# A change to a kernel

A Trainium2 kernel in Tile. Each change is traced through the code before it is run; then its result is given, and at the end why.

## The inputs

From the reference program:

~~~python
D_MODEL = 1024
BATCH = 1
SEQ = 256
DEPTH = 2
HEAD_DIM = 64
HEADS_PER_GROUP = D_MODEL // (2 * HEAD_DIM)
ATTN_GROUPS = ((128, 1), (512, 4), (2048, 16))
N_GROUPS = len(ATTN_GROUPS)
N_ATTN_HEADS = N_GROUPS * HEADS_PER_GROUP
GROUP_WIDTH = HEADS_PER_GROUP * HEAD_DIM
ATTN_OUT = GROUP_WIDTH
BLOCK = 128
REL_BUCKETS = 32
REL_MAX_DIST = 2048
NEG = -1e30
SSM_WIDTH = D_MODEL // 2
SSM_GROUP = 16
SSM_GROUPS = SSM_WIDTH // SSM_GROUP
SSM_STATE = 64
DT_MIN = 1e-3
DT_MAX = 1e-1
D_FF = 2816
QKV_COLS = 3 * N_GROUPS * GROUP_WIDTH
IN_COLS = QKV_COLS + SSM_WIDTH + 2 * D_MODEL
N_MOD = 9
EPS = 1e-6
kernel_name = "hybrid_dilated_attn_s5_macaron_adaln"
_drawn_inputs = setup_inputs
def setup_inputs(seed: int = 0) -> dict:
    key = jax.random.key(seed)
    ks = jax.random.split(key, 26)
    f32 = jnp.float32
    def nrm(k, shape, scale):
        return jax.random.normal(k, shape, f32) * scale
    G, P = SSM_GROUPS, SSM_STATE
    return {
        'x': nrm(ks[0], (BATCH, SEQ, D_MODEL), 1.0),
        'c': nrm(ks[1], (BATCH, D_MODEL), 1.0),
        'w_ada': nrm(ks[2], (DEPTH, D_MODEL, N_MOD * D_MODEL), 0.5 * D_MODEL ** -0.5),
        'b_ada': nrm(ks[3], (DEPTH, N_MOD * D_MODEL), 0.02),
        'norm_ffn1': 1.0 + nrm(ks[4], (DEPTH, D_MODEL), 0.05),
        'w_ffn1_in': nrm(ks[5], (DEPTH, D_MODEL, 2 * D_FF), D_MODEL ** -0.5),
        'w_ffn1_out': nrm(ks[6], (DEPTH, D_FF, D_MODEL), D_FF ** -0.5),
        'norm_mix': 1.0 + nrm(ks[7], (DEPTH, D_MODEL), 0.05),
        'w_in': nrm(ks[8], (DEPTH, D_MODEL, IN_COLS), D_MODEL ** -0.5),
        'rel_bias': nrm(ks[9], (REL_BUCKETS, N_ATTN_HEADS), 0.5),
        'lam_re': -0.5 + nrm(ks[10], (DEPTH, G, P), 0.01),
        'lam_im': jnp.tile(math.pi * jnp.arange(P, dtype=f32), (DEPTH, G, 1)),
        'log_dt': jax.random.uniform(ks[11], (DEPTH, G), f32, math.log(DT_MIN), math.log(DT_MAX)),
        'b_re': nrm(ks[12], (DEPTH, G, P, SSM_GROUP), (2 * SSM_GROUP) ** -0.5),
        'b_im': nrm(ks[13], (DEPTH, G, P, SSM_GROUP), (2 * SSM_GROUP) ** -0.5),
        'c_re': nrm(ks[14], (DEPTH, G, SSM_GROUP, P), SSM_STATE ** -0.5),
        'c_im': nrm(ks[15], (DEPTH, G, SSM_GROUP, P), SSM_STATE ** -0.5),
        'd_skip': nrm(ks[16], (DEPTH, G, SSM_GROUP), 1.0),
        'w_glu': nrm(ks[17], (DEPTH, SSM_WIDTH, 2 * D_MODEL), SSM_WIDTH ** -0.5),
        'w_attn_proj': nrm(ks[18], (DEPTH, ATTN_OUT, D_MODEL), ATTN_OUT ** -0.5),
        'w_out': nrm(ks[19], (DEPTH, D_MODEL, D_MODEL), D_MODEL ** -0.5),
        'norm_ffn2': 1.0 + nrm(ks[20], (DEPTH, D_MODEL), 0.05),
        'w_ffn2_in': nrm(ks[21], (DEPTH, D_MODEL, 2 * D_FF), D_MODEL ** -0.5),
        'w_ffn2_out': nrm(ks[22], (DEPTH, D_FF, D_MODEL), D_FF ** -0.5),
        'final_norm': 1.0 + nrm(ks[23], (D_MODEL,), 0.05),
    }
def setup_inputs(seed=0):
    import zlib
    import numpy as np
    out = dict(_drawn_inputs(seed))
    spreads = {}
    factors = {'b_ada': 2.945,
     'norm_ffn1': 5.343,
     'norm_mix': 7.953,
     'rel_bias': 2.725,
     'lam_re': 64.0,
     'lam_im': 56.288,
     'log_dt': 64.0,
     'b_re': 64.0,
     'b_im': 64.0,
     'c_re': 64.0,
     'c_im': 64.0,
     'norm_ffn2': 5.115}
    for name, (base, spread) in spreads.items():
        noise = np.random.default_rng([zlib.crc32(name.encode()), seed]).standard_normal(out[name].shape)
        drawn = base * np.exp(spread * noise) if base else spread * noise
        out[name] = __import__('jax').numpy.asarray(drawn.astype(out[name].dtype))
    for name, factor in factors.items():
        out[name] = (out[name] * factor).astype(out[name].dtype)
    return out
~~~

## The kernel

This version passes the check below. Parts that the changes do not touch are left out, as marked.

~~~python
import math
from contextlib import ExitStack
import numpy as np
import concourse.bass as bass
import concourse.tile as tile
from concourse import mybir
from concourse._compat import with_exitstack
F32 = mybir.dt.float32
F32R = mybir.dt.float32r
I32 = mybir.dt.int32
AF = mybir.ActivationFunctionType
ALU = mybir.AluOpType
E = mybir.EngineType
PSUM = bass.MemoryType.PSUM
DRAM = bass.MemoryType.DRAM
D = 1024
S = 256
L = 2
DFF = 2816
NH = 8
NG = 3
KC = D // 128
FC = DFF // 128
EPS = 1e-6
NEG = -1e30
GROUPS = ((128, 1), (512, 4), (2048, 16))
BLOCKS = ((0, -1), (0, 0), (1, 0), (2, 0), (0, 1))
NB = len(BLOCKS)
RAW = 4
NHB = 7
M0 = 6
X0 = 12, 19, 31, 37
def spread(nw, na):
    o = []
    for i in range(nw):
        o.append("w")
        o += ["a"] * ((i + 1) * na // nw - i * na // nw)
    return o
ADA_IN = (12, None, 12, 12, None, 4)
ADA_OUT = (2, None, 1, 6, None, 0)
ADA_MIX = (None, 10, None, None, 5, None)
BOOT = 8
OPENING = "awaawwawaaaa"
GPS = 0
MIX0, MIXN = 16, 18
EARLY = 4
SOON = 100
J0 = 2, 0
J2 = 3, 1
NZ = 6
UNITS = 33, 38, 33
def plan_units():
    kinds = []
    for sub in range(3 * L):
        if sub % 3 == 1:
            kinds += ["w"] * MIX0 + spread(MIXN, ADA_MIX[sub]) + ["w"] * (38 - MIX0 - MIXN)
        else:
            n = 6
            if sub == 0:
# ... lines 60 to 62 left out
                n += BOOT // 2
            else:
                kinds += ["w"] * n
            kinds += spread(22 - n, ADA_IN[sub]) + spread(8, ADA_OUT[sub]) + ["w"] * 3
    n = {"w": 0, "a": 0}
    order = []
    for k in kinds:
        order.append((k, n[k]))
        n[k] += 1
    return order, n["w"], n["a"]
def ada_chunks(gi):
    o = [(0, 0), (0, 1)] if gi == 0 else [((gi - 1) // 3, 3 * ((gi - 1) % 3) + 2)]
    if 0 < gi < 3 * L:
        o += [(gi // 3, 3 * (gi % 3)), (gi // 3, 3 * (gi % 3) + 1)]
    return o
def permutation():
    i = np.arange(S)
    return 2 * (i % 128) + i // 128
@with_exitstack
def trunk(ctx, tc, xT, xtok, cv, par, ssmp, cst, emat, tbl, wada, wpk, bmat, cmat, out):
    nc = tc.nc
    V, A, G, T, SY = nc.vector, nc.scalar, nc.gpsimd, nc.tensor, nc.sync
    order, NW, NA = plan_units()
    base = ctx.enter_context(tc.tile_pool(name="base", bufs=1))
    ring = ctx.enter_context(tc.tile_pool(name="ring", bufs=1))
    pp = ctx.enter_context(tc.tile_pool(name="pp", bufs=8, space=PSUM))
    dr = ctx.enter_context(tc.tile_pool(name="dr", bufs=1, space=DRAM))
    tmp = ctx.enter_context(tc.tile_pool(name="tmp", bufs=2))
    def bank(name):
        return pp.tile([128, 512], F32, tag="ps", name=name)
# ... lines 93 to 96 left out
    raw = {}
    halves = {}
    inring = [0]
    for kind, i in order:
        inring.append(inring[-1] + (kind == "a" or i not in whole))
    def pump(lim=len(order)):
        while state["dma"] < lim and inring[state["dma"]] < inring[state["low"]] + RAW:
            kind, i = order[state["dma"]]
            state["dma"] += 1
            if kind == "w" and i in whole:
                t = boot.tile([128, 2048], F32, name=f"wb{i}")
                SY.dma_start(out=t, in_=wpk[i])
                raw[("w", i)] = t
                passed(("w", i))
                continue
            t = ring.tile([128, 2048], F32, tag="raw", bufs=RAW, name="raw")
            SY.dma_start(out=t, in_=(wpk if kind == "w" else wada)[i])
            raw[(kind, i)] = t
    def passed(u):
        state["done"].add(pos[u])
        while state["low"] in state["done"]:
            state["low"] += 1
    def finish(u):
        passed(u)
        pump()
    def take_ada():
        while state["ada"] >= 8 and state["low"] < len(order) and order[state["low"]][0] == "a":
            ada_unit()
    def split_one(low=None):
        if state["split"] == len(parts):
            return
        if low is None:
            low = V
            if state["gps"]:
                low = G
                state["gps"] -= 1
        i = parts[state["split"]]
        u = ("w", i // 2)
        assert u in raw, (u, state["dma"], state["low"], order[state["low"]])
        src = raw[u][:, (i % 2) * 1024:(i % 2) * 1024 + 1024]
        hi = ring.tile([128, 8, 128], F32R, tag="hi", bufs=NHB, name="whi")
        lo = ring.tile([128, 8, 128], F32R, tag="lo", bufs=NHB, name="wlo")
        A.copy(out=hi.rearrange("p a b -> p (a b)"), in_=src)
        low.tensor_sub(out=lo.rearrange("p a b -> p (a b)"), in0=src, in1=hi.rearrange("p a b -> p (a b)"))
        halves[state["split"]] = (hi, lo)
        state["split"] += 1
        if i % 2:
            finish(u)
            del raw[u]
            take_ada()
    def look():
        lim = min(state["half"] + NHB, len(parts))
        while state["split"] < lim and ("w", parts[state["split"]] // 2) in raw:
            split_one()
    def half(ahead=True):
        i = state["half"]
        if ahead:
            look()
        assert i in halves, (i, state["split"], state["dma"], state["low"], order[state["low"]])
        state["half"] += 1
        return halves.pop(i)
    def several(n):
        i = state["half"]
        state["half"] += n
        return [halves.pop(i + j) for j in range(n)]
    cur = [None, 0]
    def wtile():
        if cur[0] is None or cur[1] == 8:
            cur[0], cur[1] = half(), 0
        k = cur[1]
        cur[1] += 1
        return cur[0][0][:, k, :], cur[0][1][:, k, :]
    def mm3(ps, wh, wl, hh, hl, start, stop):
        T.matmul(ps, lhsT=wh, rhs=hl, start=start, stop=False)
        T.matmul(ps, lhsT=wh, rhs=hh, start=False, stop=False)
        T.matmul(ps, lhsT=wl, rhs=hh, start=False, stop=stop)
    cs = base.tile([128, 385], F32, name="cs")
    prm = base.tile([128, 208], F32, name="prm")
    cb = base.tile([128, D], F32, name="cb")
    xt = base.tile([128, KC, S], F32, name="xt")
    xs = [xt[:, k, :] for k in range(KC)]
    prep_ctx = ExitStack()
    prep = prep_ctx.enter_context(tc.tile_pool(name="prep", bufs=1))
    boot_ctx = ExitStack()
    boot = boot_ctx.enter_context(tc.tile_pool(name="boot", bufs=1))
    ssp = prep.tile([128, 96], F32, name="ssp")
    A.dma_start(out=cb[0:1], in_=cv)
    eb = boot.tile([33, NB, 256], F32, name="eb")
    tb = boot.tile([33, 24], F32, name="tb")
    A.dma_start(out=eb, in_=emat)
    A.dma_start(out=tb, in_=tbl)
    xk = boot.tile([128, 2, D], F32, name="xk")
    for t in range(2):
        SY.dma_start(out=xk[:, t], in_=xtok[:, t])
    SY.dma_start(out=cs[:, 0:129], in_=cst[:, 0:129])
    SY.dma_start(out=prm, in_=par)
    SY.dma_start(out=ssp, in_=ssmp)
    pump()
    ident = cs[:, 0:128]
    ones = cs[:, 128:129]
    tvec = cs[:, 129:385]
    norms = [prm[:, 8 * i:8 * i + 8] for i in range(7)]
    bada = [prm[:, 56 + 72 * l:56 + 72 * l + 72] for l in range(L)]
    dskip = prm[:, 200:208]
    one = prep.tile([1, 128], F32, name="one")
    V.memset(one, 1.0)
    cpi = base.tile([128, 2], F32, name="cpi")
    for i, v in enumerate((-0.25, math.pi / 2)):
        V.memset(cpi[:, i:i + 1], v)
    mod = {}
    agrp = {"gi": 0, "c": 0, "m": None}
    def ada_unit(between=None):
        u = ("a", state["ada"])
        state["ada"] += 1
        w = raw.pop(u)
        gi = agrp["gi"]
        if agrp["c"] == 0:
            agrp["m"] = base.tile([128, 24], F32, name="mods", tag="mods", bufs=3)
        m = agrp["m"]
        for j in range(2):
            c = agrp["c"] if gi else 8 * j + agrp["c"] // 2
            wj = w[:, D * j:D * j + D]
            V.tensor_tensor_reduce(out=wj, in0=wj, in1=cb, scale=1.0, scalar=0.0, op0=ALU.mult, op1=ALU.add,
                                   accum_out=m[:, c:c + 1])
            agrp["c"] += 1
            if between is not None and j == 0:
                between()
        finish(u)
        if gi == 0:
            if agrp["c"] == 16:
                agrp["gi"], agrp["c"] = 1, 0
            return m
        chunks = ada_chunks(gi)
        if agrp["c"] == 8 * len(chunks):
            for n, (l, j) in enumerate(chunks):
                V.tensor_add(out=m[:, 8 * n:8 * n + 8], in0=m[:, 8 * n:8 * n + 8], in1=bada[l][:, 8 * j:8 * j + 8])
            mod[gi] = m
            agrp["gi"], agrp["c"] = gi + 1, 0
    def scale_of(sc, norm):
        s = base.tile([128, 8], F32, name="nscale", tag="nscale", bufs=2)
        V.scalar_tensor_tensor(out=s, in0=sc, scalar=1.0, in1=norm, op0=ALU.add, op1=ALU.mult)
        return s
    MU, AD, SU = ALU.mult, ALU.add, ALU.subtract
    def ts(o, i, s1, op0, s2=None, op1=None):
        if op1 is None:
            V.tensor_scalar(out=o, in0=i, scalar1=s1, scalar2=None, op0=op0)
        else:
            V.tensor_scalar(out=o, in0=i, scalar1=s1, scalar2=s2, op0=op0, op1=op1)
    def tt(o, a, b, op):
        V.tensor_tensor(out=o, in0=a, in1=b, op=op)
    def stt(o, a, s, b, op0, op1):
        V.scalar_tensor_tensor(out=o, in0=a, scalar=s, in1=b, op0=op0, op1=op1)
    stat = {}
    def stat_sq(k):
        t = tmp.tile([128, S], F32, name="sq", tag="sqa" if k == 0 else "sh", bufs=1 if k == 0 else 3)
        A.activation(out=t, in_=xs[k], func=AF.Square)
        stat[k] = t
        if k == 0:
            stat["acc"] = t
    def stat_add(k):
        if k > 0:
            V.tensor_tensor(out=stat["acc"], in0=stat["acc"], in1=stat.pop(k), op=ALU.add)
    def soon(fn):
        def run(*args):
            with tc.high_priority(offset=SOON):
                return fn(*args)
        return run
    @soon
    def stat_mm(*more):
        accs = [stat["acc"], *more]
        stat["ps"] = bank("stat")
        for t in range(2):
            for n, acc in enumerate(accs):
                T.matmul(stat["ps"][:, t:t + 1], lhsT=acc[:, 128 * t:128 * t + 128], rhs=ones, start=n == 0,
                         stop=n == len(accs) - 1)
    @soon
    def rstd_start(sums=None):
        ms, mh = (tmp.tile([128, 2], F32, name=n, tag=n, bufs=1) for n in ("ms", "mh"))
        i0 = tmp.tile([128, 2], I32, name="ri", tag="ri", bufs=1)
        ts(ms, stat["ps"][:, 0:2] if sums is None else sums, 1.0 / D, MU, EPS, AD)
        ts(i0, ms.bitcast(I32), -0.5, MU, 1597463007.0, AD)
        ts(mh, ms, -0.5, MU)
        ys = [i0.bitcast(F32)[:, c:c + 1] for c in range(2)]
        for n in range(3):
            tn = [tmp.tile([128, 1], F32, name="rt", tag="rt", bufs=4) for c in range(2)]
            yn = [tmp.tile([128, 1], F32, name="rn", tag="rn", bufs=4) for c in range(2)]
# ... lines 283 to 289 left out
    def rstd_spread(ys):
        ps = bank("rstd")
        for t in range(2):
            T.matmul(ps[:, 128 * t:128 * t + 128], lhsT=ys[t].to_broadcast([128, 128]), rhs=ident,
                     start=True, stop=True)
        return ps[:, :S]
    def split_act(src, hi, lo):
        A.copy(out=hi, in_=src)
        V.tensor_sub(out=lo, in0=src, in1=hi)
    def h_tiles(r, scale, shift, hh, hl):
        def first(k):
            t = tmp.tile([128, S], F32, name="hn", tag="sh", bufs=3)
            if k % 2:
                stt(t, xs[k], scale[:, k:k + 1], r, MU, MU)
            else:
                tt(t, xs[k], r, MU)
            return t
        t = first(0)
        for k in range(KC):
            hh.append(base.tile([128, S], F32R, name=f"hh{k}", tag=f"hh{k}"))
            hl.append(base.tile([128, S], F32R, name=f"hl{k}", tag=f"hl{k}"))
            b = shift[:, k:k + 1]
            if k % 2:
                A.activation(out=hh[k], in_=t, func=AF.Identity, bias=b)
            else:
                A.activation(out=t, in_=t, func=AF.Identity, scale=scale[:, k:k + 1], bias=b)
                A.copy(out=hh[k], in_=t)
            n = first(k + 1) if k + 1 < KC else None
            if k % 2:
                stt(hl[k], t, b, hh[k], AD, SU)
            else:
                tt(hl[k], t, hh[k], SU)
            t = n
            yield
    @soon
    def add_to_x(k, ps, gate):
        V.scalar_tensor_tensor(out=xs[k], in0=ps, scalar=gate[:, k:k + 1], in1=xs[k], op0=ALU.mult, op1=ALU.add)
    NLT = L * 16
    def small(name, n=NLT, dt=F32):
        return base.tile([128, n], dt, name=name)
    MAGIC = 12582912.0
    LN2H = float(np.float32(0.693359375))
    LN2L = math.log(2.0) - 0.693359375
    def gts(o, i, s1, op0, s2=None, op1=None):
        if op1 is None:
            G.tensor_scalar(out=o, in0=i, scalar1=s1, scalar2=None, op0=op0)
        else:
            G.tensor_scalar(out=o, in0=i, scalar1=s1, scalar2=s2, op0=op0, op1=op1)
    def gtt(o, a, b, op):
        G.tensor_tensor(out=o, in0=a, in1=b, op=op)
    def gstt(o, a, s, b, op0, op1):
        t = base.tile([128, NLT], F32, name="gst", tag="gst", bufs=2)
        gts(t, a, s, op0)
        gtt(o, t, b, op1)
    def emit_exp(o, x, pool):
        n = NLT
        k = pool.tile([128, n], F32, name="e0", tag="e0")
        r = pool.tile([128, n], F32, name="e1", tag="e1")
        p = pool.tile([128, n], F32, name="e2", tag="e2")
        ki = pool.tile([128, n], I32, name="e3", tag="e3")
        k2 = pool.tile([128, n], F32, name="e4", tag="e4")
# ... lines 351 to 371 left out
    def ssm_params(pool):
        lre, lim, ldt = ssp[:, 0:32], ssp[:, 32:64], ssp[:, 64:96]
        def tl(nm):
            return pool.tile([128, NLT], F32, name=nm, tag=nm)
# ... lines 376 to 387 left out
        def trunc(v, bits):
            m, e = math.frexp(v)
            return math.ldexp(math.floor(m * 2 ** bits) / 2 ** bits, e)
# ... lines 391 to 434 left out
    wd = dr.tile([NH, NB, 256], F32, name="wd")
    tabd = [[dr.tile([128, 2, S], F32, name=f"tab{l}_{s}") for s in range(16)] for l in range(L)]
    def table_side(l, pool):
        def turns(s):
            c = 16 * l + s
            p = pool.tile([128, S], F32, name="tp", tag="tp", bufs=3)
            q = pool.tile([128, S], F32, name="tq", tag="tq", bufs=2)
            b = pool.tile([128, S], F32, name="tr", tag="tr", bufs=1)
            A.activation(out=p, in_=tvec, func=AF.Copy, scale=fhi[:, c:c + 1])
            A.activation(out=q, in_=tvec, func=AF.Copy, scale=flo[:, c:c + 1])
            gts(b, p, -0.125, AD, MAGIC, AD)
            gts(b, b, MAGIC, SU)
            gtt(p, p, b, SU)
            gtt(p, p, q, AD)
            return p
        ns = {}
        for s in range(18):
# ... lines 452 to 454 left out
            if s >= 2:
                n = ns.pop(s - 2)
                tab = pool.tile([128, 2, S], F32, name="tb", tag="tb", bufs=2)
# ... lines 458 to 462 left out
    def gate_of(sub):
        g = base.tile([128, 8], F32, name="gate", tag="gate", bufs=2)
        ts(g, mod[sub + 1][:, 0:8], 0.5, MU)
        return g
    def pre_of(sub):
        m = mod[sub]
        return scale_of(m[:, 16:24], norms[sub]), m[:, 8:16]
    def make_next(sub, pool):
        if sub == 3 * L:
            return None
        scale, shift = pre_of(sub)
        z = pool.tile([128, KC, 2, S + 2], F32R, name="z")
        sh2 = shift.unsqueeze(2).to_broadcast([128, KC, 2])
        A.copy(out=z[:, :, 0, S:S + 2], in_=sh2)
        tt(z[:, :, 1, S:S + 2], sh2, z[:, :, 0, S:S + 2], SU)
        return scale, shift, z
    def z_act(k, nx):
        def scaled():
            if nx:
                A.activation(out=nx[2][:, k, 0, :S], in_=xs[k], func=AF.Copy, scale=nx[0][:, k:k + 1])
        if k < KC - 1:
            scaled()
        stat_sq(k)
        if k == KC - 1:
            scaled()
    def z_dve(k, nx):
        stat_add(k)
        if nx:
            stt(nx[2][:, k, 1, :S], xs[k], nx[0][:, k:k + 1], nx[2][:, k, 0, :S], MU, SU)
    @soon
    def after_x(k, nx):
# ... lines 494 to 497 left out
        if k == KC - 1:
            z_act(k, nx)
            z_dve(k - 1, nx)
            if nx:
                z_dve(k, nx)
            else:
                stat_mm(stat[k])
        if not nx:
# ... lines 506 to 508 left out
    def tick():
        while side:
            if side[0] is None:
                side.pop(0)
                break
            try:
                next(side[0])
                break
            except StopIteration:
                side.pop(0)
    def first_block(nx, sj, rj):
        scale, shift, z = nx
        look()
        hs = several(4)
        pss = [bank("b1") for _ in range(4)]
        def mm(j, w, k):
            mm3(pss[j][:, :S + 2], w[0][:, k, :], w[1][:, k, :], z[:, k, 0, :], z[:, k, 1, :], k == 0, k == KC - 1)
        hh, hl = [], []
        def steps(n, splits=0):
            for _ in range(n):
                next(ht, None)
            for _ in range(splits):
                split_one()
        for j in range(4):
            for k in range(5):
                mm(j, hs[j], k)
            if j == sj:
                stat_mm()
                ys = rstd_start()
        for j in range(4):
            for k in range(5, KC):
                mm(j, hs[j], k)
            if j == rj:
                rps = rstd_spread(ys)
                rs = tmp.tile([128, S], F32, name="rs", tag="sqa", bufs=1)
                A.copy(out=rs, in_=rps)
                ht = h_tiles(rs, scale, shift, hh, hl)
                steps(3, 1)
            if j == rj + 1:
                steps(3, 1)
        steps(KC)
        for j in range(4, NZ):
            pss.append(bank("b1"))
            w = several(1)[0]
            for k in range(KC):
                mm(j, w, k)
            if j == 4:
                state["gps"] = GPS
            split_one()
        return pss, rs, hh, hl
    def first_sublayer():
        params = ssm_params(prep)
        next(params)
        cps = [bank("c") for n in range(2)]
        for n in range(2):
            T.matmul(cps[n], lhsT=one[0:1], rhs=cb[0:1, 512 * n:512 * n + 512], start=True, stop=True)
        for n in range(2):
            A.activation(out=cb[:, 512 * n:512 * n + 512], in_=cps[n], func=AF.Silu)
        vps = [bank("vps") for _ in range(0, NB, 2)]
        for b, (g, d) in enumerate(BLOCKS):
            T.matmul(vps[b // 2][:NH, b % 2 * 256:b % 2 * 256 + 256], lhsT=tb[:, NH * g:NH * g + NH], rhs=eb[:, b, :],
                     start=True, stop=True)
        sums = boot.tile([128, 2], F32, name="sums")
        for t in range(2):
            A.activation(out=xt[:, 4 * t:4 * t + 4, :].rearrange("p a b -> p (a b)"), in_=xk[:, t], func=AF.Square,
                         accum_out=sums[:, t:t + 1])
        dg = boot.tile([128, 2, 128], F32, name="dg")
        b1, sc, sh = (boot.tile([128, 8], F32, name=n) for n in ("b1", "sc", "sh"))
        def diagonal():
            ys = rstd_start(sums)
            for t in range(2):
                ts(dg[:, t], ident, ys[t], MU)
            stt(b1, bada[0][:, 8:16], 1.0, norms[0], AD, MU)
        xr = boot.tile([128, KC, S], F32, name="xr")
        xps = []
        def xr_copy(n):
            A.copy(out=xr[:, 2 * n:2 * n + 2, :].rearrange("p a b -> p (a b)"), in_=xps[n])
        v = boot.tile([NH, NB, 256], F32, name="vsb")
        hh, hl, tiles, chunks = [], [], [], 0
        pss = []
        def mm(j, k):
            T.matmul(pss[j][:, :S], lhsT=raw[("w", j // 2)][:, 1024 * (j % 2) + 128 * k:1024 * (j % 2) + 128 * k + 128],
                     rhs=xr[:, k, :], start=k == 0, stop=k == KC - 1)
        def parts_of(k):
            hh.append(base.tile([128, S], F32R, name=f"hh{k}", tag=f"hh{k}"))
            hl.append(base.tile([128, S], F32R, name=f"hl{k}", tag=f"hl{k}"))
            A.copy(out=hh[k], in_=xr[:, k, :])
            tt(hl[k], xr[:, k, :], hh[k], SU)
        for kind in OPENING:
            if kind == "w":
                tiles += [len(tiles), len(tiles) + 1]
                pss += [bank("b1") for _ in range(2)]
                for k in range(chunks):
                    for j in tiles[-2:]:
                        mm(j, k)
                continue
            k = chunks
            m = ada_unit(diagonal if k == 0 else None)
            if k == 0:
                for n in range(KC // 2):
                    xps.append(bank("xr"))
                    for j in range(2):
                        for t in range(2):
                            T.matmul(xps[n][:, S * j + 128 * t:S * j + 128 * t + 128],
                                     lhsT=xk[:, t, 128 * (2 * n + j):128 * (2 * n + j) + 128],
                                     rhs=dg[:, t], start=True, stop=True)
                xr_copy(0)
            A.activation(out=sc[:, k:k + 1], in_=m[:, 8 + k:9 + k], func=AF.Identity, scale=norms[0][:, k:k + 1],
                         bias=b1[:, k:k + 1])
            A.activation(out=sh[:, k:k + 1], in_=m[:, k:k + 1], func=AF.Identity, bias=bada[0][:, k:k + 1])
            A.activation(out=xr[:, k, :], in_=xr[:, k, :], func=AF.Identity, scale=sc[:, k:k + 1], bias=sh[:, k:k + 1])
            chunks += 1
            for j in tiles:
                mm(j, k)
            if k == 0:
                for n in range(1, KC // 2):
                    xr_copy(n)
                for b in range(0, NB, 2):
                    n = min(NB - b, 2)
                    A.copy(out=v[:, b:b + n, :], in_=vps[b // 2][:NH, :256 * n].rearrange("p (b c) -> p b c", c=256))
            else:
                parts_of(k - 1)
        for n in params:
            pass
        G.dma_start(out=wd, in_=v)
        SY.dma_start(out=cs[:, 129:385], in_=cst[:, 129:385])
        SY.dma_start(out=xt, in_=xT)
        parts_of(KC - 1)
        for i in range(BOOT // 2):
            del raw[("w", i)]
        for i in range(4):
            split_one()
        return pss, hh, hl
    def backwards(t):
        e = t[:, 127:128]
        return bass.AP(tensor=e.tensor, offset=e.offset, ap=[list(e.ap[0]), [128, 2], [-1, 128]])
    def in_time(t):
        return t.rearrange("p (m k) -> p k m", k=2)
    def first_out(ps, rs):
        t = tmp.tile([128, S], F32, name="fo", tag="sh", bufs=3)
        b = tmp.tile([128, 1], F32, name="fb", tag="fb", bufs=4)
        tt(t, ps[:, :S], rs, MU)
        V.tensor_copy(out=b, in_=ps[:, S:S + 1])
        return t, b
    def ffn_sub(sub, nx, close):
        if nx is None:
            with tc.manual_schedule():
                pss, hh, hl = first_sublayer()
            rs = None
        else:
            with tc.manual_schedule(engines={E.PE}):
                pss, rs, hh, hl = first_block(nx, *(J2 if sub % 3 == 2 else J0))
        close()
        fctx = ExitStack()
        fp = fctx.enter_context(tc.tile_pool(name=f"ffn{sub}", bufs=1, reuse_waits="tile"))
        if sub in (0, 2):
            side.extend([None] * (12 if sub == 0 else 8) + [table_side(sub // 2, fp)])
        ah, al = [], []
        def flat(t):
            return t.rearrange("p a b -> p (a b)")
        def column(q, j, ahead):
            if pss:
                return pss.pop(0), rs is not None
            ps = bank("pc") if q is None else q
            wh, wl = half(ahead)
            for k in range(KC):
                mm3(ps[:, j * S:j * S + S], wh[:, k, :], wl[:, k, :], hh[k], hl[k], k == 0, k == KC - 1)
            return ps[:, j * S:j * S + S], False
        for p in range(FC // 2):
            sl = fp.tile([128, 2, S], F32, name="sl", tag="sl", bufs=2)
            mu = fp.tile([128, 2, S], F32, name="mu", tag="mu", bufs=2)
            a = fp.tile([128, 2, S], F32R, name=f"ah{p}")
            b = fp.tile([128, 2, S], F32R, name=f"al{p}")
            for g in range(2):
                q = None if len(pss) > 1 else bank("pc")
                whole = not pss
                for j in range(2):
                    ps, rough = column(q, j, p < FC // 2 - 1 or g == 0)
                    if rough:
                        t, c = first_out(ps, rs)
                        if g == 0:
                            A.activation(out=sl[:, j], in_=t, func=AF.Silu, bias=c)
                        else:
                            stt(mu[:, j], t, c, sl[:, j], AD, MU)
                    elif not whole:
                        if g == 0:
                            A.activation(out=sl[:, j], in_=ps[:, :S], func=AF.Silu)
                        else:
                            V.tensor_mul(out=mu[:, j], in0=sl[:, j], in1=ps[:, :S])
                if whole:
                    if g == 0:
                        A.activation(out=flat(sl), in_=q, func=AF.Silu)
                    else:
                        V.tensor_mul(out=flat(mu), in0=flat(sl), in1=q)
                tick()
            tick()
            split_act(flat(mu), flat(a), flat(b))
            ah += [a[:, 0], a[:, 1]]
# ... lines 707 to 709 left out
        for d in range(KC):
            ps = bank("fo")
            for k in range(FC):
                wh, wl = wtile()
# ... lines 714 to 721 left out
    def mix_sub(sub, l, nx, close):
        with tc.manual_schedule(engines={E.PE}):
            pss, rs, hh, hl = first_block(nx, *(J2 if sub % 3 == 2 else J0))
        close()
        mctx = ExitStack()
        mp = mctx.enter_context(tc.tile_pool(name=f"mix{sub}", bufs=1, reuse_waits="tile"))
        if 1:
            sctx = ExitStack()
            sp = sctx.enter_context(tc.tile_pool(name=f"ssm{sub}", bufs=1, reuse_waits="tile"))
            bT = sp.tile([128, 2, 4, 128], F32, name="bT")
            G.dma_start(out=bT, in_=bmat[l])
            tabs, bts = {}, {}
            def load_tab(s):
                tabs[s] = sp.tile([128, 2, S], F32, name="tab", tag="tab", bufs=3)
                G.dma_start(out=tabs[s], in_=tabd[l][s])
            def load_bias(p):
                bts[p] = mp.tile([128, 2, 128 * NB], F32, name="bt", tag="bt", bufs=1)
                row = wd[2 * p, 0:1, :]
                G.dma_start(out=bts[p].rearrange("p a (b c) -> p (a b) c", c=128),
                            in_=bass.AP(tensor=row.tensor, offset=row.offset, ap=[[1, 128], [256, 2 * NB], [1, 128]]))
# ... lines 742 to 744 left out
            cT = sp.tile([128, 2, 16, 16], F32, name="cT", tag="xs", bufs=4)
            ct = sp.tile([128, 2, 16, 16], F32, name="ct", tag="xs", bufs=4)
            cw = sp.tile([128, 2, 16, 32], F32, name="cw")
# ... lines 748 to 751 left out
            def ctt(o, a, b, op):
                V.tensor_tensor(out=o, in0=a, in1=b, op=op)
# ... lines 754 to 765 left out
            for j in range(4):
                t, c = first_out(pss.pop(0), rs)
                a = sp.tile([128, S], F32, name="u", tag="uh", bufs=4)
                A.activation(out=in_time(a), in_=t.rearrange("p (k m) -> p k m", k=2), func=AF.Identity, bias=c)
                us.append(a)
            ev = {}
            now = [0]
            def at(slot, fn, *args):
                ev.setdefault(slot, []).append((fn, args))
            def tock():
                for fn, args in ev.pop(now[0], ()):
                    fn(*args)
                now[0] += 1
            prods, yps, bus, yys = {}, {}, {}, {}
            def ssm_in(s):
                for n in (s, s + 1):
                    bus[n] = bank("bu")
                for i in range(2):
                    for n in (s, s + 1):
                        q, jj = divmod(n, 4)
                        r = slice(32 * jj, 32 * jj + 32)
                        T.matmul(bus[n][:, i * S:i * S + S], lhsT=bT[r, i, q, :], rhs=us[q][r], start=True, stop=True,
                                 tile_position=(32 * jj, 0))
            def ssm_turn(s):
                tab = tabs[s]
                pv = bus.pop(s).rearrange("p (i t) -> p i t", i=2)
                pq = sp.tile([128, 2, 2, S], F32, name="pq", tag="pq", bufs=1)
                p1, p2 = pq[:, 0], pq[:, 1]
                tt(pq, pv.unsqueeze(1).to_broadcast([128, 2, 2, S]),
                   tab.unsqueeze(2).to_broadcast([128, 2, 2, S]), MU)
                tt(p1[:, 0], p1[:, 0], p2[:, 1], AD)
                tt(p1[:, 1], p1[:, 1], p2[:, 0], SU)
                prods[s] = (p1, p2)
            def ssm_scan(s):
# ... lines 800 to 805 left out
                x = sp.tile([128, 2, S], F32, name="xs", tag="xs", bufs=4)
# ... lines 807 to 811 left out
            def ssm_out(q):
                yps[q] = bank("yps")
                for i in range(2):
                    for jj in range(4):
                        T.matmul(yps[q][32 * jj:32 * jj + 32, :S], lhsT=cw[:, i, 4 * q + jj, :],
                                 rhs=prods[4 * q + jj][:, i], start=i == 0, stop=i == 1, tile_position=(0, 32 * jj))
            def ssm_skip(q):
                yys[q] = tmp.tile([128, S], F32, name="yy", tag="sqa", bufs=1)
                stt(yys[q], us[q], dskip[:, 4 * l + q:4 * l + q + 1], yps.pop(q)[:, :S], MU, AD)
            def ssm_gelu(q):
                g = yys[q]
                A.activation(out=g, in_=g, func=AF.Gelu_apprx_tanh)
                yh.append(sp.tile([128, S], F32R, name="yh", tag="uh", bufs=4))
                A.copy(out=yh[q].rearrange("p (k m) -> p k m", k=2), in_=in_time(g))
            def ssm_low(q):
                yl.append(sp.tile([128, S], F32R, name="yl", tag="ul", bufs=4))
                V.tensor_tensor(out=yl[q].rearrange("p (k m) -> p k m", k=2), in0=in_time(yys.pop(q)),
                                in1=yh[q].rearrange("p (k m) -> p k m", k=2), op=SU)
            oh = mp.tile([128, 4, S], F32R, name="oh")
            ol = mp.tile([128, 4, S], F32R, name="ol")
            qk, vv, po, pr, pts, dgs = {}, {}, {}, {}, {}, []
            KTS = (((0, 1), (0, 0), (1, 0), (2, 0)), ((0, 1), (1, 1), (2, 1), (0, 0)))
            def att_s(p, qt):
                t = qk[p]
                pr[p, qt] = [bank("lg") for j in range(2)]
                for n, (g, kt) in enumerate(KTS[qt]):
                    for j in range(2):
                        T.matmul(pr[p, qt][j][:, 128 * n:128 * n + 128],
                                 lhsT=t[64 * j:64 * j + 64, g, 128 * qt:128 * qt + 128],
                                 rhs=t[64 * j:64 * j + 64, 3 + g, 128 * kt:128 * kt + 128],
                                 start=True, stop=True, tile_position=(64 * j, 0))
            def att_max(p, qt, j):
                bt = bts[p]
                lg = mp.tile([128, 512], F32, name="lg", tag="lg", bufs=4)
                st = mp.tile([128, 4], F32, name="st", tag="st", bufs=4)
                V.tensor_tensor_reduce(out=lg, in0=pr[p, qt][j], in1=bt[:, j, 128 * qt:128 * qt + 512], scale=1.0,
                                       scalar=-3.0e38, op0=AD, op1=ALU.max, accum_out=st[:, 0:1])
                ts(st[:, 1:2], st[:, 0:1], -1.0, MU)
                pr[p, qt][j] = (lg, st)
                if qt == 1 and p < 3 and j == 1:
                    load_bias(p + 1)
            def att_exp(p, qt):
                for lg, st in pr[p, qt]:
                    A.activation(out=lg, in_=lg, func=AF.Exp, bias=st[:, 1:2], accum_out=st[:, 2:3])
            def att_norm(p, qt):
                for lg, st in pr[p, qt]:
                    V.reciprocal(out=st[:, 3:4], in_=st[:, 2:3])
                    A.activation(out=lg, in_=lg, func=AF.Copy, scale=st[:, 3:4])
            def att_t(p, qt):
                pts[p, qt] = []
                for lg, st in pr.pop((p, qt)):
                    pt = bank("pt")
                    for n in range(4):
                        T.transpose(pt[:, 128 * n:128 * n + 128], lg[:, 128 * n:128 * n + 128], ident)
                    pts[p, qt].append(pt)
            def att_ev(p, qt):
                o = []
                for pt in pts[p, qt]:
                    ptb = mp.tile([128, 512], F32, name="ptb", tag="ptb", bufs=2)
                    A.copy(out=ptb, in_=pt)
                    o.append(ptb)
                pts[p, qt] = o
            def att_v(p, qt):
                vt = vv[p // 2]
                if qt == 0:
                    po[p] = bank("po")
                pb = pts.pop((p, qt))
                for n, (g, kt) in enumerate(KTS[qt]):
                    for j in range(2):
                        h = 2 * p + j
                        T.matmul(po[p][64 * j:64 * j + 64, 128 * qt:128 * qt + 128],
                                 lhsT=vt[:, g, kt, 64 * (h % 4):64 * (h % 4) + 64],
                                 rhs=pb[j][:, 128 * n:128 * n + 128], start=n == 0, stop=n == 3,
                                 tile_position=(0, 64 * j))
            def att_out(p):
                split_act(backwards(po.pop(p)), oh[:, p, :].rearrange("p (k m) -> p k m", k=2),
                          ol[:, p, :].rearrange("p (k m) -> p k m", k=2))
# ... lines 889 to 910 left out
            def v_quad(b):
                t = mp.tile([128, 3, 2, 256], F32, name="vt", tag="vt", bufs=2)
                for g in range(3):
                    ps = bank("v")
                    hs = [half(), half()]
                    for tt_ in range(2):
                        o = ps[:, 256 * tt_:256 * tt_ + 256]
                        for k in range(KC):
# ... lines 919 to 922 left out
                            T.matmul(o, lhsT=hl[k][:, sl], rhs=wh, start=k == 0, stop=False)
                            T.matmul(o, lhsT=hh[k][:, sl], rhs=wh, start=False, stop=False)
                            T.matmul(o, lhsT=hh[k][:, sl], rhs=wl, start=False, stop=k == KC - 1)
                        tock()
                    A.copy(out=t[:, g].rearrange("p a b -> p (a b)"), in_=ps)
                vv[b] = t
            def qk_pair(p):
                t = mp.tile([128, 6, S], F32, name="qk", tag="qk", bufs=2)
                for i in range(6):
                    if pss:
# ... lines 933 to 935 left out
                        continue
                    ps = bank("qk")
                    wh, wl = half()
                    for k in range(KC):
                        mm3(ps[:, :S], wh[:, k, :], wl[:, k, :], hh[k], hl[k], k == 0, k == KC - 1)
                    if i < 3:
                        A.activation(out=t[:, i].rearrange("p (k m) -> p k m", k=2), in_=backwards(ps), func=AF.Copy,
                                     scale=0.125)
                    else:
                        A.copy(out=t[:, i], in_=ps[:, :S])
                    tock()
                qk[p] = t
# ... lines 948 to 955 left out
            for i in range(3):
                big = mp.tile([128, 3, 512], F32, name="thb", tag="qk" if i else "vt", bufs=2)
                tslots += [big[:, n] for n in range(3)]
            for dp in range(4):
                for gi in range(2):
                    ps = bank("gt")
                    for j in range(2):
                        wh, wl = half()
                        for k in range(KC):
                            mm3(ps[:, j * S:j * S + S], wh[:, k, :], wl[:, k, :], hh[k], hl[k], k == 0, k == KC - 1)
                        tock()
                    t = tslots.pop(0)
                    A.activation(out=t, in_=ps, func=AF.Tanh, scale=0.5)
                    th[gi, dp] = t
            for dp in range(4):
                ps = bank("ap")
                wh, wl = half()
                for j in range(2):
# ... lines 974 to 978 left out
            for dp in range(4):
                pa, pb = bank("ga"), bank("gb")
                for q in (pb, pa):
                    wh, wl = half()
# ... lines 983 to 986 left out
                tb = mp.tile([128, 512], F32, name="tb", tag="lg", bufs=4)
# ... lines 988 to 991 left out
                for j in range(2):
                    k = 2 * dp + j
                    a = base.tile([128, S], F32R, name=f"hh{k}", tag=f"hh{k}")
                    b = base.tile([128, S], F32R, name=f"hl{k}", tag=f"hl{k}")
                    split_act(th[0, dp][:, j * S:j * S + S], a, b)
                    mh.append(a)
                    ml.append(b)
            assert not ev
            sctx.close()
            gate = gate_of(sub)
            nxt = make_next(sub + 1, mctx.enter_context(tc.tile_pool(name=f"z{sub}", bufs=1, reuse_waits="tile")))
            look()
            hs = several(4)
            pss = [bank("mo") for _ in range(4)]
            for k in range(KC):
                for j in range(4):
                    mm3(pss[j][:, :S], hs[j][0][:, k, :], hs[j][1][:, k, :], mh[k], ml[k], k == 0, k == KC - 1)
            for d in range(KC):
                if d < 4:
                    ps = pss[d]
                else:
                    ps = bank("mo")
                    wh, wl = half()
                    for k in range(KC):
# ... lines 1016 to 1024 left out
            def close():
                done()
                prep_ctx.close()
# ... lines 1028 to 1030 left out
    for k in range(0, KC, 2):
        tt(xt[:, k:k + 2, :], xt[:, k:k + 2, :], r.unsqueeze(1).to_broadcast([128, 2, S]), MU)
        SY.dma_start(out=out[:, k:k + 2, :], in_=xt[:, k:k + 2, :])
    close()
def tiles(w):
    k, n = w.shape
    return w.reshape(k // 128, 128, n // 128, 128).transpose(0, 2, 1, 3)
def pack_layer(l, a):
    seq = []
    def cols(t, n):
        seq.append(t[:, n])
    def ffn(w_in, w_out):
        t = tiles(w_in)
        for p in range(FC // 2):
            for half in range(2):
                for j in range(2):
                    cols(t, half * FC + 2 * p + j)
        t = tiles(w_out)
        for d in range(KC):
            cols(t, d)
# ... lines 1051 to 1054 left out
    def vq(b):
        for g in range(NG):
            n = 24 + 4 * g + 2 * b
            seq.append(t[:, n:n + 2].reshape(16, 128, 128))
    def qkp(p):
        for i in range(2):
            for g in range(NG):
                cols(t, 12 * i + 4 * g + p)
# ... lines 1063 to 1085 left out
def t5_bucket(dist):
    max_exact = 16
    d = np.maximum(dist, max_exact).astype(np.float32)
    large = max_exact + (np.log(d / max_exact) / np.log(2048 / max_exact) * (32 - max_exact)).astype(np.int32)
    large = np.minimum(large, 31)
    return np.where(dist < max_exact, dist, large).astype(np.int32)
def layouts(a):
# ... lines 1093 to 1095 left out
    xtok = a["x"][0][perm].reshape(2, 128, D).transpose(1, 0, 2)
    par = np.zeros((128, 208), f)
    nm = [a["norm_ffn1"], a["norm_mix"], a["norm_ffn2"]]
    for s in range(6):
        par[:, 8 * s:8 * s + 8] = nm[s % 3][s // 3].reshape(8, 128).T
    par[:, 48:56] = a["final_norm"].reshape(8, 128).T
    for l in range(L):
        par[:, 56 + 72 * l:56 + 72 * l + 72] = a["b_ada"][l].reshape(72, 128).T
    for l in range(L):
        par[:, 200 + 4 * l:204 + 4 * l] = a["d_skip"][l].reshape(4, 128).T
    ssmp = np.zeros((128, 96), f)
    for l in range(L):
        for i, v in enumerate((a["lam_re"][l], a["lam_im"][l], np.repeat(a["log_dt"][l][:, None], 64, axis=1))):
            ssmp[:, 32 * i + 16 * l:32 * i + 16 * l + 16] = v.reshape(16, 128).T
    cst = np.ones((128, 385), f)
    cst[:, 0:128] = np.eye(128)
    cst[:, 129:385] = np.arange(S)
    emat = np.zeros((33, NB, 256), f)
    for b, (g, odd) in enumerate(BLOCKS):
        w, d = GROUPS[g]
        for n in range(256):
            delta = 254 - 2 * n + odd
            if delta >= 0 and delta % d == 0 and delta <= w:
                emat[int(t5_bucket(np.array(delta))), b, n] = 1.0
            else:
                emat[32, b, n] = NEG
    tbl = np.concatenate([a["rel_bias"], np.ones((1, 24), f)], axis=0)
    t = a["w_ada"][0][:, :2 * D].T.reshape(2, 8, 128, 1024).transpose(1, 2, 0, 3)
    wada = [t[:, :, ::1].reshape(8, 128, 2048)]
    for gi in range(1, 3 * L + 1):
        for l, j in ada_chunks(gi):
            w = a["w_ada"][l][:, 1024 * j:1024 * j + 1024].T.reshape(4, 2, 128, 1024).transpose(0, 2, 1, 3)
            wada.append(w.reshape(4, 128, 2048))
    wada = np.concatenate(wada, axis=0)
    wp = np.concatenate([pack_layer(l, a) for l in range(L)], axis=0)
# ... lines 1131 to 1133 left out
    for l in range(L):
        for i, (b, c) in enumerate(((a["b_re"], a["c_re"]), (a["b_im"], a["c_im"]))):
            for g in range(32):
# ... lines 1137 to 1139 left out
                cmat[l, 64 * gl:64 * gl + 64, i, g // 2] = c[l, g].T
    return dict(xT=xT, xtok=xtok, cv=a["c"], par=par, ssmp=ssmp, cst=cst, emat=emat, tbl=tbl, wada=wada, wpk=wpk, bmat=bmat, cmat=cmat)
def kernel(**inputs):
    import concourse.bacc as bacc
# ... lines 1144 to 1148 left out
    for name, v in lay.items():
        v = np.ascontiguousarray(v)
        arrays[name] = v
        args.append(nc.dram_tensor(name, v.shape, mybir.dt.from_np(v.dtype), kind="ExternalInput").ap())
    args.append(nc.dram_tensor("out", (128, KC, S), F32, kind="ExternalOutput").ap())
    with tile.TileContext(nc, schedule_with_timeline_sim=True) as tc:
        with tc.manual_schedule(engines={E.SP, E.Pool, E.Activation}):
            trunk(tc, *args)
# ... lines 1157 to 1163 left out
~~~

## The check

Each version is built for the chip and then run in the instruction-level simulator with its race detector on. The run must end, and the outputs must be finite and agree with the reference within bounds. A version can fail by a data race, a semaphore race, a deadlock, NaN or inf, wrong values, a read of memory that it has not written, or a refusal by the build. The simulator fills memory that was never written with NaN and refuses most reads of bytes that still belong to an earlier tile. Tile gives a tile its slot at its first write; tiles of one tag take their slots in the order in which the code first writes them, while other ready work may be reordered; a deadlock over slots is found when the kernel is built.

## Change 1, to the kernel above

~~~diff
--- before.py
+++ after.py
@@ -183,14 +183,14 @@
     A.dma_start(out=cb[0:1], in_=cv)
     eb = boot.tile([33, NB, 256], F32, name="eb")
     tb = boot.tile([33, 24], F32, name="tb")
+    A.dma_start(out=cs[:, 0:129], in_=cst[:, 0:129])
     A.dma_start(out=eb, in_=emat)
     A.dma_start(out=tb, in_=tbl)
+    A.dma_start(out=prm, in_=par)
+    A.dma_start(out=ssp, in_=ssmp)
     xk = boot.tile([128, 2, D], F32, name="xk")
     for t in range(2):
         SY.dma_start(out=xk[:, t], in_=xtok[:, t])
-    SY.dma_start(out=cs[:, 0:129], in_=cst[:, 0:129])
-    SY.dma_start(out=prm, in_=par)
-    SY.dma_start(out=ssp, in_=ssmp)
     pump()
     ident = cs[:, 0:128]
     ones = cs[:, 128:129]
@@ -589,10 +589,8 @@
         def mm(j, k):
             T.matmul(pss[j][:, :S], lhsT=raw[("w", j // 2)][:, 1024 * (j % 2) + 128 * k:1024 * (j % 2) + 128 * k + 128],
                      rhs=xr[:, k, :], start=k == 0, stop=k == KC - 1)
-        def parts_of(k):
-            hh.append(base.tile([128, S], F32R, name=f"hh{k}", tag=f"hh{k}"))
+        def low_part(k):
             hl.append(base.tile([128, S], F32R, name=f"hl{k}", tag=f"hl{k}"))
-            A.copy(out=hh[k], in_=xr[:, k, :])
             tt(hl[k], xr[:, k, :], hh[k], SU)
         for kind in OPENING:
             if kind == "w":
@@ -604,36 +602,36 @@
                 continue
             k = chunks
             m = ada_unit(diagonal if k == 0 else None)
-            if k == 0:
-                for n in range(KC // 2):
-                    xps.append(bank("xr"))
-                    for j in range(2):
-                        for t in range(2):
-                            T.matmul(xps[n][:, S * j + 128 * t:S * j + 128 * t + 128],
-                                     lhsT=xk[:, t, 128 * (2 * n + j):128 * (2 * n + j) + 128],
-                                     rhs=dg[:, t], start=True, stop=True)
-                xr_copy(0)
+            if k:
+                low_part(k - 1)
+            if k % 2 == 0:
+                n = k // 2
+                xps.append(bank("xr"))
+                for j in range(2):
+                    for t in range(2):
+                        T.matmul(xps[n][:, S * j + 128 * t:S * j + 128 * t + 128],
+                                 lhsT=xk[:, t, 128 * (k + j):128 * (k + j) + 128],
+                                 rhs=dg[:, t], start=True, stop=True)
+                xr_copy(n)
             A.activation(out=sc[:, k:k + 1], in_=m[:, 8 + k:9 + k], func=AF.Identity, scale=norms[0][:, k:k + 1],
                          bias=b1[:, k:k + 1])
             A.activation(out=sh[:, k:k + 1], in_=m[:, k:k + 1], func=AF.Identity, bias=bada[0][:, k:k + 1])
             A.activation(out=xr[:, k, :], in_=xr[:, k, :], func=AF.Identity, scale=sc[:, k:k + 1], bias=sh[:, k:k + 1])
+            hh.append(base.tile([128, S], F32R, name=f"hh{k}", tag=f"hh{k}"))
+            A.copy(out=hh[k], in_=xr[:, k, :])
             chunks += 1
             for j in tiles:
                 mm(j, k)
-            if k == 0:
-                for n in range(1, KC // 2):
-                    xr_copy(n)
+            if k == 1:
                 for b in range(0, NB, 2):
                     n = min(NB - b, 2)
                     A.copy(out=v[:, b:b + n, :], in_=vps[b // 2][:NH, :256 * n].rearrange("p (b c) -> p b c", c=256))
-            else:
-                parts_of(k - 1)
         for n in params:
             pass
         G.dma_start(out=wd, in_=v)
         SY.dma_start(out=cs[:, 129:385], in_=cst[:, 129:385])
         SY.dma_start(out=xt, in_=xT)
-        parts_of(KC - 1)
+        low_part(KC - 1)
         for i in range(BOOT // 2):
             del raw[("w", i)]
         for i in range(4):
~~~

### Trace

1. The diff, hunk by hunk.
 - Hunk 1: loads of `cs[:, 0:129]`, `prm` and `ssp` move from the SP queue to the Activation queue. The `cs` load now precedes `eb` and `tb`. Destinations and shapes are unchanged.
 - Hunk 2: `parts_of` becomes `low_part`, which allocates only `hl{k}` and subtracts `hh[k]` from `xr[:, k, :]`.
 - Hunk 3: the four `xr` banks (tag `ps`) were all written at chunk 0. They are now written one per even chunk, with `xr_copy(n)` right after each. `hh[k]` is allocated and written after the affine activation of chunk k. `low_part(k - 1)` follows `ada_unit`. The copies of `vps` into `v` move from chunk 0 to chunk 1.
 - Hunk 4: the tail call becomes `low_part(KC - 1)`.

2. Moved loads. Is anything read under these names before its load is issued? The readers of `ident`, `prm` and `ssp` come later: `norms`, `bada`, `ssm_params(prep)`, and `diagonal` with `ts(dg[:, t], ident, ys[t], MU)`. All three loads still stand in the code before them, and Tile derives the waits from tile accesses. The second load of `cs[:, 129:385]` stays on SP and covers other columns. Loads issued from ACT and from SP are both hardware-generated, so a plain fp32 load is legal on either queue. This closes.

3. `hh`/`hl` ordering. At chunk k, `hh[k]` is written by `A.copy(out=hh[k], in_=xr[:, k, :])` after the affine activation. `low_part(k - 1)` runs at chunk k, for k at least 1.
 - k=1: `low_part(0)` reads `hh[0]` and `xr[:, 0, :]`, both written in trip 0.
 - k=4: `low_part(3)` reads `hh[3]`, written in trip 3.
 - After the loop: `low_part(7)` reads `hh[7]`, written in trip 7.
 
 Both lists are appended in index order and reach length 8. Every index meets a list entry that exists.

4. `xr` contents. `xr_copy(n)` fills `xr[:, 2n:2n+2]` from `xps[n]`. With n = k // 2, trip 0 fills chunks 0 and 1, trip 2 fills 2 and 3, trip 4 fills 4 and 5, trip 6 fills 6 and 7. The matmul columns `128 * (k + j)` equal the old `128 * (2 * n + j)` for even k. Trip 1 applies its affine to `xr[:, 1]`, already filled in trip 0. Values agree with the old code, provided every matmul can be issued.

5. PSUM banks. `pp` has `bufs=8`, every `bank(...)` is `[128, 512]` F32 with tag `ps`, so 2 KiB per partition, one bank. The Trainium skill's PSUM page gives 8 banks per partition, so nothing is left outside the pool. Who holds banks through the opening? `OPENING = "awaawwawaaaa"` unrolls to a0, w, a1, a2, w, w, a3, w, a4, a5, a6, a7: eight a, four w. Each w does `pss += [bank("b1") for _ in range(2)]` and at once writes both in `for k in range(chunks)`, since chunks is at least 1 by then.

6. Lifetime of the `b1` banks. `mm(j, k)` uses `start=k == 0, stop=k == KC - 1`, so each accumulates from chunk 0 to chunk 7. `pss` is returned by `first_sublayer` and first read in `ffn_sub`, where `column` pops it and `A.activation(out=sl[:, j], in_=ps[:, :S], func=AF.Silu)` (for `g == 0`) or `V.tensor_mul(out=mu[:, j], in0=sl[:, j], in1=ps[:, :S])` (for `g == 1`) consumes it. No line releases a `b1` bank before the mm of chunk 7.

7. Running the new allocation in code order.
 - Before the loop: c0, c1, then three `vps` banks, 5 in all. c0 and c1 are freed once the two Silu activations have read them.
 - a0: xr0 makes six requested; it is freed after `xr_copy(0)`.
 - first w: b1 0 and 1, eight requested. This fits even before any release.
 - a1: the copies into `v` free the three `vps` banks.
 - a2: xr1, taking a released bank. Held: b1 0-1 and xr1, and xr1 is freed by `xr_copy(1)`.
 - second and third w: b1 2 to 5. Held: six.
 - a3: odd, no bank.
 - fourth w: b1 6 and 7, both written for chunks 0 to 3. Held: eight of eight.
 - a4: `k % 2 == 0`, so `xps.append(bank("xr"))` and its matmuls need a ninth live bank.

8. Could one of the eight be free at a4? `tiles` is [0..7] and all eight still owe chunks 4 to 7. Chunk 4 of `mm` reads `xr[:, 4, :]`, which is written by `xr_copy(2)` from `xps[2]`, the very bank that has no slot. So xr2 waits for a release of some `b1` bank, every `b1` release waits for chunk 7 of its accumulation and its reader in `ffn_sub`, and chunk 4 of that accumulation waits for xr2. The cycle is closed.

9. Could another order escape it? `first_sublayer` runs inside `with tc.manual_schedule():`, while tiles of one tag take slots in the order of their first writes: b1 6 and 7 are first written before xr2. Even a scheduler free to move work elsewhere cannot give xr2 a slot ahead of them. The old code avoided this because all four xr banks were requested at chunk 0, before the second w, and were copied out in trip 0.

10. Is the count of four w in agreement with the rest? `BOOT = 8`, and the tail does `for i in range(BOOT // 2): del raw[("w", i)]`, deleting four units. `mm` reads `raw[("w", j // 2)]` for j up to 7. Eight columns and eight banks is therefore consistent, and it filled PSUM exactly in the old code.

11. Remaining places. The copies into `v` at chunk 1 still precede `G.dma_start(out=wd, in_=v)`, and they read `vps` banks no one has reused. GpSimd touches no PSUM here. `ada_unit` and the raw ring are called in the same order, so `finish` and `pump` are unaltered. The left-out parts of `ffn_sub` and `rstd_start` come after the stall or request no bank in the lines that matter; the verdict does not rest on them.

12. Weighing. The loads, the part splitting and the indices hold. The bank request at chunk 4 meets eight live accumulators on every schedule, and their completion depends on it. The forecast is a deadlock over PSUM slots, found when the kernel is scheduled at build time, before any value is computed.

Verdict before the run: it deadlocks (chance of passing: 3 in 100).

### Result

The version deadlocked.

~~~text
DeadlockException: Deadlock detected!
Tile xr_369 (needed by I-370, InstMatmult from kernel.py::612) is waiting for a slot of tag 'ps' of pool 'pp' (bufs=8); all of that tag's slots are held by b1_281, b1_282, b1_320, b1_321, b1_328, b1_329, b1_353, b1_354.
Tile raw_409 (needed by I-410, InstDMACopy from kernel.py::113) is waiting for a slot of tag 'raw' (without tag= or offset=, a tile's tag is its name) of pool 'ring' (bufs=4); all of that tag's slots are held by raw_303, raw_338, raw_365, raw_390.
If the tiles on a line above must be live at the same time, raise bufs= for their tag or give some of them another tag.
  line 1152, in kernel: with tile.TileContext(nc, schedule_with_timeline_sim=True) as tc:
~~~

## Trying a fix

Steps 7 and 8 found it: `xr_369` is xr2 at a4, and the eight `b1` names are the accumulators. `raw_409` likely only follows, through `low_part(4)` stalling VectorE. All `xr` banks must precede the fourth w, so chunks 0 to 3 take one each.

~~~diff
--- before.py
+++ after.py
@@ -605,11 +605,11 @@
             if k:
                 low_part(k - 1)
-            if k % 2 == 0:
-                n = k // 2
+            if k < KC // 2:
+                n = k
                 xps.append(bank("xr"))
                 for j in range(2):
                     for t in range(2):
                         T.matmul(xps[n][:, S * j + 128 * t:S * j + 128 * t + 128],
-                                 lhsT=xk[:, t, 128 * (k + j):128 * (k + j) + 128],
+                                 lhsT=xk[:, t, 128 * (2 * n + j):128 * (2 * n + j) + 128],
                                  rhs=dg[:, t], start=True, stop=True)
                 xr_copy(n)
~~~

At a1 the `xr` bank meets three `vps` and two `b1` banks, six in all; at a3 it meets six `b1`, seven in all. Each is released by its `xr_copy`, so the fourth w gets its last pair. Chunks 2n and 2n + 1 are filled in trip n, never after their affine. The risk left is a fault hidden by the deadlock, perhaps in the moved loads or left-out lines, and it looks small. Chance of passing: 92 in 100.

The patched version passed the check.

The pass confirms that requesting the four `xr` banks in trips 0 to 3 removes the cycle. The patched version was not run on a chip. No run tested the moved loads or `low_part` alone, nor settled the likely reading of `raw_409`. The patch cures the fault. It gives up the change's requests at trips 4 and 6, and makes one request in each of trips 0 to 3. The printed lines show no other place to mend.

## Why change 1 failed

The deciding rule is the slot count: a `ps` slot must be free before a ninth tile is first written, and accumulators that need the ninth tile's data cannot free one. It comes from `bufs=8` in the code; the Trainium skill's PSUM page gives eight banks per partition. The original was protected by requesting and copying out all four `xr` banks in trip 0, before the first `w`.

On a chip. The build stops while the instructions are being ordered, so no program exists and nothing reaches a chip.

The trace in hindsight. The forecast was right, and steps 7 and 8 decided it. Step 1 is false in one count: "Hunk 4: the tail call becomes `low_part(KC - 1)`"; the diff has three hunks, and that line stands in the third. The trace did not foresee the ring's line in the message. The build that stopped left the moved loads and indices of steps 2 to 4 open; the patched version keeps the moved loads and `low_part`, and passed. No deciding step rested on left-out lines.

To carry over. When a change spreads PSUM bank requests over later trips of a loop that also opens long accumulations, count the live banks at each trip in code order, and where all of them are held, check whether every holder's release waits for the data that the new bank would deliver.
